# A change to a kernel

A Trainium2 kernel in raw Bass. Each change is traced through the code before it is run; then its result is given, and at the end why.

## The inputs

From the reference program:

~~~python
D_MODEL = 1024
BATCH = 1
SEQ = 512
DEPTH = 2
DEC_BATCH = 8
DEC_SEQ = 1
PAST_LEN = 2048
PAGE_SIZE = 128
HEAD_DIM = 64
N_HEADS_A = D_MODEL // 256
N_HEADS_B = D_MODEL // 256
N_HEADS_C = D_MODEL // 256
DK_B = 128
DV_B = 128
DIL_PATTERNS = ((128, 1), (512, 4), (2048, 16))
WIN_MAX = 2048
ROPE_THETA = 10000.0
CONV_K = 4
DELTA_CHUNK = 64
SB_BLOCK = 128
SB_QK_SCALE = 0.3
PEER_HEADS = 8
PEER_KEYS = 128
PEER_TOPK = 16
PEER_KEY_DIM = 128
PEER_EXPERTS = PEER_KEYS * PEER_KEYS
PEER_BLOCK = 128
RMS_EPS = 1e-6
A_W = N_HEADS_A * HEAD_DIM
B_QK = N_HEADS_B * DK_B
B_V = N_HEADS_B * DV_B
C_W = N_HEADS_C * HEAD_DIM
CONV_CH = 2 * B_QK + B_V
IN_SPLITS = (A_W, A_W, A_W, B_QK, B_QK, B_V, B_V, N_HEADS_B, N_HEADS_B, C_W, C_W, C_W)
N_IN = 3 * A_W + 2 * B_QK + 2 * B_V + 2 * N_HEADS_B + 3 * C_W
kernel_name = 'hybrid_dilated_delta_stickbreak_peer_step'
~~~

The reference program's inputs, by name, type and shape:

~~~text
x_prompt: float32 [1, 512, 1024]
x_sample: float32 [8, 1, 1024]
cache_win_k: float32 [2, 8, 2048, 4, 64]
cache_win_v: float32 [2, 8, 2048, 4, 64]
cache_sb_k: float32 [2, 160, 128, 4, 64]
cache_sb_v: float32 [2, 160, 128, 4, 64]
state_conv: float32 [2, 8, 3, 1536]
state_delta: float32 [2, 8, 4, 128, 128]
page_table: int32 [8, 16]
c_prompt: float32 [1, 1024]
c_sample: float32 [8, 1024]
w_ada: float32 [2, 1024, 6144]
b_ada: float32 [2, 6144]
norm1_g: float32 [2, 1024]
norm2_g: float32 [2, 1024]
w_in: float32 [2, 1024, 3592]
b_q_c: float32 [2, 256]
b_k_c: float32 [2, 256]
qnorm_a: float32 [2, 64]
knorm_a: float32 [2, 64]
conv_w: float32 [2, 4, 1536]
a_log: float32 [2, 4]
dt_bias: float32 [2, 4]
gnorm_b: float32 [2, 128]
w_out: float32 [2, 1024, 1024]
peer_wq: float32 [2, 1024, 1024]
peer_keys: float32 [2, 8, 2, 128, 64]
peer_u: float32 [2, 16384, 1024]
peer_v: float32 [2, 16384, 1024]
~~~

## The kernel

This version passes the check below. Parts that the changes do not touch are left out, as marked.

~~~python
from contextlib import ExitStack
import numpy as np
import concourse.bass as bass
from concourse import mybir
P = 128
D = 1024
KD = D // P
SEQ = 512
NT = SEQ // P
TILES = NT + 1
NB = 8
DEPTH = 2
HD = 64
NH = 4
AW = NH * HD
# ... lines 16 to 22 left out
PH = 8
PK = 128
TOPK = 16
EXPERTS = PK * PK
SLOTS = PH * TOPK
SROWS = PH * NB
# ... lines 29 to 31 left out
MOD = 6 * D
GBLK = 512
# ... lines 34 to 51 left out
def constants():
# ... lines 53 to 73 left out
    for window, dil in ((128, 1), (512, 4), (2048, 16)):
# ... lines 75 to 93 left out
    own = np.zeros((P, 4, NH))
# ... lines 95 to 117 left out
    def __init__(self, layer, tiles, rows=P):
        self.l, self.tiles, self.rows, self.nt = layer, tiles, rows, len(tiles)
        self.t0 = tiles[0]
        self.sample = rows == NB
        self.n = rows if self.sample else P * self.nt
        self.first = not self.sample and tiles[0] == 0
# ... lines 124 to 128 left out
        self.rows, self.x, self.sample = rows, x, sample
# ... lines 130 to 136 left out
FLUSH_AFTER = 3
# ... lines 138 to 140 left out
def build(nc, ins, outs):
    x_prompt, x_sample = ins["x_prompt"], ins["x_sample"]
    with ExitStack() as ctx:
        def sem(name):
            return ctx.enter_context(nc.semaphore(name))
        arena_cols = 53208
        AR = Arena(ctx.enter_context(nc.sbuf_tensor("arena", [P, arena_cols], F32)), arena_cols)
        ps2 = [ctx.enter_context(nc.psum_tensor(f"banks{2 * i}{2 * i + 1}", [P, 2 * GBLK], F32))[:, :] for i in range(4)]
        ps = [ps2[i // 2][:, (i % 2) * GBLK:(i % 2 + 1) * GBLK] for i in range(8)]
        MODD = [nc.dram_tensor(f"modulation{l}", [NB + 1, MOD], F32, kind="Internal").ap() for l in range(DEPTH)]
        ROWS = nc.dram_tensor("rows_of_samples", [NB, W_IN], F32, kind="Internal").ap()
        loaded = sem("loaded")
        loaded2 = sem("loaded2")
        stored = sem("stored")
        dve_own = sem("dve_own")
        act_own = sem("act_own")
        pe2act = sem("pe2act")
        act2pe = sem("act2pe")
        gathered = [sem(f"gathered{i}") for i in range(GR)]
        freed_by_dve = sem("freed_by_dve")
# ... lines 161 to 166 stand in the diff
        gated = sem("gated")
        weights_turned = sem("weights_turned")
        diag_ready = sem("diag_ready")
        flushed = sem("flushed")
        partial_sums = sem("partial_sums")
        sample_summed = sem("sample_summed")
        tokens_in_psum = sem("tokens_in_psum")
        added = sem("added")
        gain_loaded = sem("gain_loaded")
# ... lines 176 to 184 left out
        IDI = [AR.room(SLOTS).bitcast(I32) for _ in range(4)]
        GT = [AR.room(SLOTS) for _ in range(4)]
# ... lines 187 to 189 left out
        class Picks:
            def __init__(self, lists):
# ... lines 192 to 194 left out
                self.IDX = self.AI
                self.SS = AR.room(lists)
        PICKS, PICKS_S = Picks(PH), Picks(1)
        IDT = [AR.room(P).bitcast(I32) for _ in range(3)]
# ... lines 199 to 210 left out
        SC = [None, AR.room(2 * PH, PK)]
# ... lines 212 to 217 left out
        SC[0] = AR.sbuf[:, AR.at - KD * (CW_ + 8):AR.at - KD * (CW_ + 8) + 2 * PH * PK].rearrange("p (a b) -> p a b", a=2 * PH)
# ... lines 219 to 222 left out
        ident = cst("ident")
        vec, act_, pe_, sp_, pool_ = nc.vector, nc.scalar, nc.tensor, nc.sync, nc.gpsimd
# ... lines 225 to 252 left out
        def choose(l, r, lists, T, sc, index, gt, to_act, from_act, to_pe=None):
            TV, TI, TF, BV, BI, AF, BF, AI, IDX, SSP = T.TV, T.TI, T.TF, T.BV, T.BI, T.AF, T.BF, T.AI, T.IDX, T.SS
# ... lines 255 to 315 left out
            vec.tensor_tensor(IDX[0:r], AF[0:r], BF[0:r], ALU.add).then_inc(dve_own, 1)
            vec.wait_ge(dve_own, 1).then_inc(dve_own, -1)
            if to_pe is not None:
                vec.sem_inc(to_pe, 1)
            vec.tensor_copy(index[0:r], IDX[0:r])
            g3 = gt[0:r].rearrange("p (h k) -> p h k", h=lists)
            vec.tensor_tensor(g3, BV[0:r], bc(BV[0:r, :, 0], 2, TOPK), ALU.subtract).then_inc(to_act, 1)
            yield
            vec.wait_ge(from_act, 1).then_inc(from_act, -1)
            vec.tensor_reduce(SSP[0:r], g3, AX, ALU.add).then_inc(dve_own, 1)
            vec.wait_ge(dve_own, 1).then_inc(dve_own, -1)
            vec.reciprocal(SSP[0:r], SSP[0:r]).then_inc(dve_own, 1)
            vec.wait_ge(dve_own, 1).then_inc(dve_own, -1)
# ... lines 329 to 334 stand in the diff
            m = Room()
            nt, n_ = u.nt, u.n
            AR.at = WK
            BT_at = AR.at
            m.BT = AR.room(CC, n_ + 3)
            BT_end = AR.at
            PZ_at = AR.at
            m.PZ = AR.room(nt, NH * DK)
            m.BA = AR.room(nt, 8)
# ... lines 344 to 349 left out
            rest = AR.at
# ... lines 351 to 356 left out
            AR.at = rest
            m.HT = AR.room(KD, n_ + NB)
# ... lines 359 to 414 left out
        def sample_room(u, base, limit):
# ... lines 416 to 429 left out
            rest = AR.at
# ... lines 431 to 471 left out
            rooms = [AR.room(AW) for _ in range(NB)]
# ... lines 473 to 496 left out
        def lane(tag, ps):
# ... lines 498 to 507 left out
            pe2dve = sem("pe2dve_" + tag)
# ... lines 509 to 511 left out
            dve2act = sem("dve2act_" + tag)
            act2dve = sem("act2dve_" + tag)
# ... lines 514 to 520 left out
            paged = [sem(f"{tag}_paged{i}") for i in range(2 if tag == "sample" else 0)]
            half_landed = [sem(f"{tag}_half_landed{i}") for i in range(4 if tag == "sample" else 0)]
            half_free = [sem(f"{tag}_half_free{i}") for i in range(2 if tag == "sample" else 0)]
# ... lines 524 to 526 left out
            def modulate(l, W, width, begin=0, end=MOD):
# ... lines 528 to 562 left out
                def pe():
                    for t in range(ticks):
                        n = t
                        if n < chunks:
                            pe_.wait_ge(w_landed[n % ring], 16).then_inc(w_landed[n % ring], -16)
                            if n >= 2:
                                pe_.wait_ge(dve_free, 1).then_inc(dve_free, -1)
                            for k in range(KD):
                                last = pe_.matmul(ps[n % 2][0:R9, 0:width], CT[:, k, :], W[n % ring][:, k, :], start=(k == 0), stop=(k == KD - 1))
                            last.then_inc(pe2dve, 1)
                        if t == ticks - 1:
                            pe_.wait_ge(dve_free, 2).then_inc(dve_free, -2)
                        yield
                def dve():
                    for t in range(ticks):
                        n = t - 1
                        if 0 <= n < chunks:
                            vec.wait_ge(pe2dve, 1).then_inc(pe2dve, -1)
                            vec.sem_inc(w_used, 1)
                            want = 32 if gain(n) else 16
                            vec.wait_ge(k_landed[n % 2], want).then_inc(k_landed[n % 2], -want)
                            if n >= 2:
                                vec.wait_ge(v_landed[n % 2], 16).then_inc(v_landed[n % 2], -16)
                            vec.tensor_tensor(MT[n % 2], ps[n % 2][0:R9, 0:width], BA[n % 2], ALU.add).then_inc(dve_own, 1)
                            vec.wait_ge(dve_own, 1).then_inc(dve_own, -1)
                            vec.sem_inc(dve_free, 1)
                            if gain(n):
                                vec.scalar_tensor_tensor(MT[n % 2], MT[n % 2], 1.0, NG[n % 2], ALU.add, ALU.mult).then_inc(dve_own, 1)
                                vec.wait_ge(dve_own, 1).then_inc(dve_own, -1)
                            vec.sem_inc(dve2sp, 1)
                        yield
                AR.at = mark
                return ticks, {"sp": sp, "pe": pe, "dve": dve}
            def norm(u, shift, H, HT, SEG, SQ, SMALL, ahead):
                r, nt = u.rows, u.nt
                SS, RS = SMALL[0:r, 0:nt], SMALL[0:r, 8:8 + nt]
# ... lines 599 to 604 left out
                def act():
                    for t in range(ticks):
                        if t == 0:
# ... lines 608 to 612 left out
                            act_.activation(RS, RS, ACT.Exp, scale=-0.5).then_inc(act2dve, 1)
# ... lines 614 to 620 left out
                def dve():
                    for t in range(ticks):
                        i = t - 1
                        if i == 0:
                            vec.wait_ge(act2dve, 1).then_inc(act2dve, -1)
                            vec.wait_ge(loaded, 16).then_inc(loaded, -16)
                        if 0 <= i < nt:
                            h = H[i][0:r, :]
                            vec.scalar_tensor_tensor(h, X[0:r, u.tiles[i], :], RS[:, i:i + 1], SEG[0:r, D:2 * D], ALU.mult, ALU.mult).then_inc(dve_own, 1)
                            vec.wait_ge(dve_own, 1).then_inc(dve_own, -1)
                            vec.tensor_tensor(h, h, SEG[0:r, 0:D], ALU.add).then_inc(dve2pe, 1)
                        yield
                def pe():
                    for t in range(ticks):
                        i = t - 2
                        if 0 <= i < nt:
                            pe_.wait_ge(dve2pe, 1).then_inc(dve2pe, -1)
                            for half in range(2):
                                for j in range(4):
                                    k = half * 4 + j
                                    last = pe_.transpose(ps[2 * (i % 2) + half][:, j * P:j * P + r], H[i][0:r, k * P:(k + 1) * P], ident[0:r, 0:r])
                                last.then_inc(pe2act, 1)
                        yield
# ... lines 644 to 649 left out
            def project(u, m, s=None):
# ... lines 651 to 666 left out
                T = m.TMP
# ... lines 668 to 810 left out
                def dve():
                    for t in range(ticks):
                        if t < pairs:
                            vec.tensor_tensor(m.SQ[t], channels(t), channels(t), ALU.mult).then_inc(dve2pe, 1)
                        if t == pairs and u.last:
                            vec.tensor_copy(m.LC, TAIL.rearrange("p c j -> p j c")).then_inc(dve2pe, 1)
                        j = t - pairs - 3
                        if 0 <= j < pairs:
                            k = channels(j)
                            vec.wait_ge(act2dve, 1).then_inc(act2dve, -1)
                            vec.scalar_tensor_tensor(k, k, DK ** -0.5 if j < pairs // 2 else 1.0, m.RN[j], ALU.mult, ALU.mult)
                        yield
                def pe():
                    for t in range(ticks):
                        j = t - 1
                        if 0 <= j < pairs:
                            pe_.wait_ge(dve2pe, 1).then_inc(dve2pe, -1)
                            for i in range(2):
                                last = pe_.matmul(ps[j][:, i * n_:(i + 1) * n_], cst("ones"), m.SQ[j][:, i, :], start=True, stop=True)
                            last.then_inc(pe2act, 1)
                        if j == pairs and u.last:
                            pe_.wait_ge(dve2pe, 1).then_inc(dve2pe, -1)
                            pe_.transpose(ps[4][0:(KW - 1) * CC, 0:P], m.LC.rearrange("p j c -> p (j c)"), ident).then_inc(pe2act, 1)
                        yield
# ... lines 835 to 862 left out
            def heads(u, m):
# ... lines 864 to 868 left out
                SS = m.HSS[0:r, 0:nt * 8].rearrange("p (t h) -> p t h", t=nt)
# ... lines 870 to 957 left out
                def pe():
                    for t in range(ticks):
                        if t in (1, 3) and not u.sample:
                            pe_.wait_ge(dve2pe, 1).then_inc(dve2pe, -1)
                            if t == 3:
                                pe_.wait_ge(act2pe, 1).then_inc(act2pe, -1)
                            for i in range(4):
                                for j in range(nt):
                                    last = pe_.transpose(ps[i][:, j * P:(j + 1) * P], (m.QKC if t == 1 else m.QKA)[:, j, i * P:(i + 1) * P], ident)
                                last.then_inc(pe2act, 1)
                        if t == ticks - 1 and not u.sample:
                            pe_.wait_ge(act2pe, 1).then_inc(act2pe, -1)
                        yield
# ... lines 971 to 1008 left out
                def dve():
                    for t in range(ticks):
                        k = t - 6
                        if 0 <= k < len(items):
                            i, h = items[k]
                            vec.wait_ge(pe2dve, 1).then_inc(pe2dve, -1)
                            vec.reciprocal(m.DEN[:, k:k + 1], m.DEN[:, k:k + 1]).then_inc(dve_own, 1)
                            vec.wait_ge(dve_own, 1).then_inc(dve_own, -1)
                            vec.tensor_scalar(m.O[:, i, h * HD:(h + 1) * HD], ps[4 + k % 2][:, 0:HD], m.DEN[:, k:k + 1], None, ALU.mult).then_inc(dve2pe, 1)
                        k = t - 1
                        if 0 <= k < len(items):
                            w = width(k)
                            vec.wait_ge(scores_ready, 1).then_inc(scores_ready, -1)
                            vec.tensor_tensor(m.SM[k % 3][:, 0:w], ps[k % 2][:, 0:w], cst("log_count")[:, SEQ - w:SEQ], ALU.add).then_inc(dve_own, 1)
                            vec.wait_ge(dve_own, 1).then_inc(dve_own, -1)
                            vec.sem_inc(dve_free, 1)
                            vec.tensor_reduce(m.NM[:, k:k + 1], m.SM[k % 3][:, 0:w], AX, ALU.max, negate=True).then_inc(dve2act, 1)
                        yield
# ... lines 1027 to 1041 left out
            def attend_c(u, m):
# ... lines 1043 to 1119 left out
                def dve():
                    for t in range(ticks):
                        k = t - 2
                        if 0 <= k < len(items):
                            h, j = items[k]
                            w = width(j)
                            vec.wait_ge(act2dve, 1).then_inc(act2dve, -1)
                            sp_t = m.SP[h % len(m.SP)][j]
                            i_ = vec.scalar_tensor_tensor(sp_t[:, 0:w], ps[k % 3][:, 0:w], 0.0, m.E1[k % 3][:, 0:w], ALU.max, ALU.add)
                            if j == 0:
                                i_.then_inc(dve_own, 1)
                                vec.wait_ge(dve_own, 1).then_inc(dve_own, -1)
                                for ks in (per_head - 1, per_head - 2):
                                    own = part(m.SP[h % len(m.SP)], ks)[:, 0:P]
                                    i_ = vec.tensor_tensor(own, own, cst("strict_upper"), ALU.mult)
                            i_.then_inc(dve2pe, 1)
                        yield
# ... lines 1137 to 1231 left out
            def delta_inverse(u, m):
# ... lines 1233 to 1265 left out
                def dve():
                    for t in range(ticks):
                        n = (t - 5) // 2
                        if t >= 5 and t % 2 == 1 and n < len(rounds):
                            v, i = rounds[n]
                            vec.wait_ge(pe2dve, 1).then_inc(pe2dve, -1)
                            if v == 0:
                                vec.tensor_tensor(H4(m.R[:, i, :]), bc(ident, 1, NH), H4(ps[n % 2][:, :]), ALU.subtract)
                                vec.tensor_tensor(H4(m.T[:, i, :]), bc(ident, 1, NH), H4(m.LM[n % 2]), ALU.subtract).then_inc(dve_own, 1)
                                vec.wait_ge(dve_own, 1).then_inc(dve_own, -1)
                            else:
                                vec.tensor_tensor(m.R[:, i, :], m.R[:, i, :], ps[2 + n % 2][:, :], ALU.subtract)
                                vec.tensor_tensor(m.T[:, i, :], m.T[:, i, :], ps[4 + n % 2][:, :], ALU.subtract)
                        n = (t - 1) // 2
                        if t % 2 == 1 and n < len(rounds):
                            v, i = rounds[n]
                            vec.tensor_tensor(H4(m.LM[n % 2]), H4(m.L[:, i, :]), bc(cst("levels")[:, v * P:(v + 1) * P], 1, NH), ALU.mult).then_inc(dve2pe, 1)
                        yield
                return ticks, {"pe": pe, "dve": dve, "act": act}
            def delta_scan(u, m):
                nt = u.nt
                U, WT = m.L, m.T
                first = nt + 1
                ticks = first + 4 * nt + 1
                def pe():
                    for t in range(ticks):
# ... lines 1292 to 1297 left out
                        if t >= first and i < nt and phase == 0:
# ... lines 1299 to 1303 left out
                            last.then_inc(pe2dve, 1)
                        if t >= first and i < nt and phase == 2:
# ... lines 1306 to 1312 left out
                            last.then_inc(pe2dve, 1)
# ... lines 1314 to 1326 left out
                def dve():
                    for t in range(ticks):
                        if t == 0:
                            if u.first:
                                vec.memset(S, 0.0).then_inc(dve2pe, 1)
                            else:
                                vec.sem_inc(dve2pe, 1)
                        i, phase = (t - first) // 4, (t - first) % 4
                        if t >= first and i < nt and phase == 1:
                            vec.wait_ge(pe2dve, 1).then_inc(pe2dve, -1)
                            vec.tensor_tensor(m.VN, U[:, i, :], ps[4][:, :], ALU.subtract).then_inc(dve2pe, 1)
                        if t >= first and i < nt and phase == 3:
                            vec.wait_ge(pe2dve, 1).then_inc(pe2dve, -1)
# ... lines 1340 to 1355 left out
            def gated_norm(u, m, ahead):
# ... lines 1357 to 1359 left out
                SS = m.NSS[0:r, 0:nt * NH]
# ... lines 1361 to 1366 left out
                def act():
                    for t in range(ticks):
                        if t == 1:
                            act_.wait_ge(dve2act, 1).then_inc(dve2act, -1)
                            rsqrt(SS, SS, 1.0 / DK).then_inc(act2dve, 1)
                        yield
                def dve():
                    for t in range(ticks):
                        if t == 0:
                            vec.tensor_tensor(SQ, o, o, ALU.mult).then_inc(dve_own, 1)
                            vec.wait_ge(dve_own, 1).then_inc(dve_own, -1)
                            vec.tensor_reduce(SS, SQ.rearrange("p t (h e) -> p (t h) e", h=NH), AX, ALU.add).then_inc(dve2act, 1)
                        if t == 2:
                            for i in range(nt):
                                vec.tensor_tensor(by_head(m.PZ[0:r], i), by_head(m.PZ[0:r], i), bc(m.GN[0:r], 1, NH), ALU.mult)
                            vec.wait_ge(act2dve, 1).then_inc(act2dve, -1)
                            for i in range(nt):
                                last = vec.tensor_tensor(by_head(o, i), by_head(o, i), bc(SS[:, i * NH:(i + 1) * NH], 2, P), ALU.mult)
                            last.then_inc(dve_own, 1)
                            vec.wait_ge(dve_own, 1).then_inc(dve_own, -1)
                            vec.tensor_tensor(o, o, m.PZ[0:r], ALU.mult)
                        yield
# ... lines 1389 to 1391 left out
            def out_projection(u, m):
                r, nt, n_ = u.rows, u.nt, u.n
                groups = [(j, i) for j in range(4) for i in range(nt)]
                first = nt + 1
# ... lines 1396 to 1410 left out
                def pe():
                    for t in range(ticks):
# ... lines 1413 to 1419 left out
                        if 0 <= g < len(groups):
# ... lines 1421 to 1430 left out
                            last.then_inc(pe2dve, 1)
# ... lines 1432 to 1443 left out
                def dve():
                    for t in range(ticks):
                        g = t - first - 1
                        if 0 <= g < len(groups):
                            j, i = groups[g]
                            c = slice(j * CW_, (j + 1) * CW_)
                            x = X[0:r, u.tiles[i], c]
                            if g == 0:
                                vec.wait_ge(loaded, 16).then_inc(loaded, -16)
                            vec.wait_ge(pe2dve, 1).then_inc(pe2dve, -1)
                            if i == nt - 1:
                                vec.sem_inc(w_used, 1)
                            vec.tensor_tensor(m.TM[g % 2][0:r, :], bank(g)[0:r, 0:CW_], m.GP1[0:r, c], ALU.mult).then_inc(dve_own, 1)
                            vec.wait_ge(dve_own, 1).then_inc(dve_own, -1)
                            vec.sem_inc(dve_free, 1)
                            vec.tensor_tensor(x, x, m.TM[g % 2][0:r, :], ALU.add)
                        yield
# ... lines 1461 to 1469 left out
            def queries(u, m):
                r, nt, n_ = u.rows, u.nt, u.n
                first = PH + 3
# ... lines 1473 to 1484 left out
                def pe():
                    for t in range(ticks):
                        if t == 0:
                            pe_.wait_ge(loaded2, 16 * PH).then_inc(loaded2, -16 * PH)
# ... lines 1489 to 1516 left out
                def act():
                    for t in range(ticks):
# ... lines 1519 to 1523 left out
                        if 0 <= h < PH:
                            act_.wait_ge(pe2act, 1).then_inc(pe2act, -1)
                            if h % 2 == 1:
                                act_.sem_inc(w_used, 1)
# ... lines 1528 to 1537 left out
            def queries_sample(u, m):
# ... lines 1539 to 1544 left out
                def dve():
                    for t in range(ticks):
                        if t == 0:
                            vec.memset(m.QZ, 0.0).then_inc(dve2act, 1)
                        yield
                def pe():
                    for t in range(ticks):
                        if t == 0:
                            pe_.wait_ge(loaded2, 16 * PH).then_inc(loaded2, -16 * PH)
# ... lines 1554 to 1557 left out
                        if 0 <= h < PH:
# ... lines 1559 to 1562 left out
                            for k in range(KD):
                                last = pe_.matmul(ps[0][:, h * NB:(h + 1) * NB], m.W[h // 2][:, k, (h % 2) * P:(h % 2 + 1) * P], m.HT[:, k, 0:NB],
                                                  start=(k == 0), stop=(k == KD - 1))
                            if h == PH - 1:
                                last.then_inc(pe2act, 1)
                        if t == PH + 3:
                            pe_.wait_ge(act2pe, 1).then_inc(act2pe, -1)
                            for x in range(2):
                                for h in range(PH):
                                    last = pe_.matmul(ps[x][0:SROWS, 0:P], m.QZ[x * HD:(x + 1) * HD, h * SROWS:(h + 1) * SROWS],
                                                      m.KK[x * HD:(x + 1) * HD, h, :], start=(h == 0), stop=(h == PH - 1))
                                last.then_inc(pe2act, 1)
                        yield
                def act():
                    for t in range(ticks):
# ... lines 1578 to 1581 left out
                        if t == PH + 2:
                            act_.wait_ge(pe2act, 1).then_inc(pe2act, -1)
                            act_.sem_inc(w_used, 4)
                            act_.wait_ge(dve2act, 1).then_inc(dve2act, -1)
                            own = m.QZ.rearrange("p (h e) -> p h e", e=SROWS + NB)[:, :, 0:NB]
                            act_.copy(own, ps[0][:, 0:PH * NB].rearrange("p (h b) -> p h b", b=NB)).then_inc(act2pe, 1)
                        if t == PH + 4:
                            act_.wait_ge(pe2act, 2).then_inc(pe2act, -2)
                            for x in range(2):
# ... lines 1591 to 1611 stand in the diff
                            vec.sem_inc(chosen, 1)
                        yield
                def act():
                    gt = GT_S[0:SROWS] if u.sample else GT[u.sets + i]
                    for t in range(ticks):
                        if t == CHOOSE_YIELDS:
                            act_.wait_ge(dve2act, 1).then_inc(dve2act, -1)
                            act_.activation(gt, gt, ACT.Exp).then_inc(act2dve, 1)
                        if t == after and u.sample:
                            act_.wait_ge(pe2act, 1).then_inc(pe2act, -1)
                            act_.copy(H2S[0:SROWS, 0:GBLK], ps[0][0:SROWS, :])
                            act_.copy(H2S[0:SROWS, GBLK:D], ps[1][0:SROWS, :]).then_inc(act2dve, 1)
                        yield
                def pe():
                    for t in range(ticks):
                        if t == 0 and u.sample:
                            for half in range(2):
# ... lines 1629 to 1639 stand in the diff
                l = u.l
                NP_ = NB * NH
                pair = lambda a: a.rearrange("p (b h) -> p b h", h=NH)
                beta, eg = m.BG[:, :, 0:NH], m.BG[:, :, NH:8]
                sd4 = m.SD.rearrange("p (b h) v -> p b h v", h=NH)
                base = 12
                ahead = 3
                ticks = base + 8 + 3
                def sp():
# ... lines 1649 to 1665 left out
                def act():
                    for t in range(-ahead, ticks):
                        if t == -2:
                            act_.wait_ge(pe2act, 1).then_inc(pe2act, -1)
                            act_.copy(m.DB[0:NB, 0:GBLK], ps[0][0:NB, :])
                            act_.copy(m.DB[0:NB, GBLK:2 * GBLK], ps[1][0:NB, :]).then_inc(act2pe, 1)
                        if t == 0:
                            act_.wait_ge(pe2act, 1).then_inc(pe2act, -1)
                            act_.copy(m.DB[0:NB, 2 * GBLK:3 * GBLK], ps[0][0:NB, :]).then_inc(act2sp, 1)
                            act_.activation(m.BE8[0:NB, NH:8], m.G[0:NB, 1, 0, :], ACT.Exp)
                            act_.copy(m.BE8[0:NB, 0:NH], m.G[0:NB, 0, 0, :]).then_inc(act2pe, 1)
                        if t == 3:
                            act_.wait_ge(dve2act, 1).then_inc(dve2act, -1)
                            act_.activation(m.QKV, m.CV, ACT.Silu).then_inc(act2dve, 1)
                        if t == 6:
                            act_.wait_ge(pe2act, 1).then_inc(pe2act, -1)
                            rsqrt(m.RNS, ps[0][:, 208:272], 1.0).then_inc(act2dve, 1)
                        yield
                def pe():
                    for t in range(-ahead, ticks):
# ... lines 1686 to 1691 left out
                        if t == 1:
# ... lines 1693 to 1699 left out
                            last.then_inc(pe2dve, 1)
# ... lines 1701 to 1703 left out
                        if t == 8:
# ... lines 1705 to 1709 left out
                            last.then_inc(pe2dve, 1)
                        if t == 10:
# ... lines 1712 to 1714 left out
                            last.then_inc(pe2dve, 1)
                        k = t - base - 1
                        if 0 <= k < 8:
                            pe_.wait_ge(dve2pe, 1).then_inc(dve2pe, -1)
                            pe_.matmul(ps[1 - k % 2][:, :], cst("ones"), m.DGS[k % 2].rearrange("p a b -> p (a b)"), start=True, stop=True).then_inc(pe2dve, 1)
                        yield
                def dve():
                    for t in range(-ahead, ticks):
                        if t == 2:
                            vec.wait_ge(pe2dve, 1).then_inc(pe2dve, -1)
# ... lines 1725 to 1737 left out
                            i_.then_inc(dve2act, 1)
                        if t == 4:
                            vec.wait_ge(act2dve, 1).then_inc(act2dve, -1)
                            qk = m.QKV[:, 0:8, :].rearrange("p c b -> p (c b)")
                            vec.tensor_tensor(m.SQS, qk, qk, ALU.mult).then_inc(dve2pe, 1)
                        if t == 7:
                            vec.wait_ge(act2dve, 1).then_inc(act2dve, -1)
# ... lines 1745 to 1755 left out
                        if t == 9:
                            vec.wait_ge(pe2dve, 1).then_inc(pe2dve, -1)
# ... lines 1758 to 1768 left out
                        if t == 11:
                            vec.wait_ge(pe2dve, 1).then_inc(pe2dve, -1)
# ... lines 1771 to 1776 left out
                        if 0 <= k < 8:
                            vec.wait_ge(pe2dve, 1).then_inc(pe2dve, -1)
# ... lines 1779 to 1784 left out
                        if 0 <= k < 8:
                            vec.tensor_tensor(m.DGS[k % 2], bc(ident, 1, 4), bc(m.VVS[:, 4 * k:4 * k + 4], 2, P), ALU.mult).then_inc(dve2pe, 1)
                        yield
                return ahead + ticks, {"sp": sp, "pe": pe, "act": act, "dve": dve}
            def windows_sample(u, m):
# ... lines 1790 to 1796 left out
                late = mid + 7
                ticks = late + NB + 3
                def load(dst, what, b, done):
# ... lines 1800 to 1803 left out
                    own = outs[f"win_{what}_sample"][l, b, 0].rearrange("h e -> (h e)").partition_broadcast(3)
                    sp_.dma_start(dst[0:3, 3, 0:AW], own).then_inc(done, 16)
# ... lines 1806 to 1823 left out
                def pe():
                    for t in range(ticks):
# ... lines 1826 to 1830 left out
                        if t == mid:
                            pe_.wait_ge(act_free, 2).then_inc(act_free, -2)
                            pe_.wait_ge(dve2pe, 1).then_inc(dve2pe, -1)
                            pe_.transpose(ps[0][:, 0:P], m.Z, ident).then_inc(pe2dve, 1)
                        if t == mid + 2:
                            pe_.wait_ge(dve2pe, 1).then_inc(dve2pe, -1)
                            pe_.matmul(ps[1][0:1, 0:P], m.MX[:, 0:1], ident, start=True, stop=True).then_inc(pe2dve, 1)
                        if t == mid + 4:
                            pe_.wait_ge(dve2pe, 1).then_inc(dve2pe, -1)
                            pe_.matmul(ps[0][:, 0:NB * NH], cst("ones", 1), m.MB, start=True, stop=True).then_inc(pe2dve, 1)
# ... lines 1841 to 1849 left out
                        if 0 <= b < NB:
# ... lines 1851 to 1856 left out
                            last.then_inc(pe2dve, 1)
                        yield
                def act():
                    for t in range(ticks):
                        b = t - 1
                        if 0 <= b < NB:
                            act_.wait_ge(pe2act, 1).then_inc(pe2act, -1)
                            if b >= 2:
                                act_.wait_ge(dve2act, 1).then_inc(dve2act, -1)
                            act_.mul(m.QB[b % 2], ps[b % 2][:, 0:AW], HD ** -0.5).then_inc(act_own, 1)
                            act_.wait_ge(act_own, 1).then_inc(act_own, -1)
                            act_.sem_inc(act_free, 1)
                            act_.sem_inc(act2dve, 1)
                        if t == mid + 6:
                            act_.wait_ge(dve2act, 3).then_inc(dve2act, -3)
# ... lines 1872 to 1876 left out
                def dve():
                    for t in range(ticks):
# ... lines 1879 to 1885 left out
                        if 0 <= b < NB:
                            vec.wait_ge(act2dve, 1).then_inc(act2dve, -1)
# ... lines 1888 to 1891 left out
                            vec.sem_inc(k_used, 1)
                            vec.sem_inc(dve2act, 1)
# ... lines 1894 to 1899 left out
                        if t == mid + 1:
                            vec.wait_ge(pe2dve, 1).then_inc(pe2dve, -1)
                            vec.tensor_reduce(m.MX[:, 0:1], ps[0][:, 0:P], AX, ALU.max).then_inc(dve2pe, 1)
                        if t == mid + 3:
                            vec.wait_ge(pe2dve, 1).then_inc(pe2dve, -1)
                            vec.tensor_reduce(m.MB.rearrange("p (b h) -> p b h", b=NB),
                                              ps[1][0:1, 0:P].rearrange("p (b s h) -> p b h s", b=NB, s=ns), AX, ALU.max).then_inc(dve2pe, 1)
                        if t == mid + 5:
                            vec.wait_ge(pe2dve, 1).then_inc(pe2dve, -1)
                            mb = ps[0][:, 0:NB * NH].rearrange("p (b h) -> p b h", b=NB)
                            vec.tensor_tensor(z4(m.WZ), z4(m.Z), bc(mb, 2, ns), ALU.subtract).then_inc(dve2act, 1)
                        b = t - late - 1
                        if 0 <= b < NB:
                            vec.wait_ge(pe2dve, 1).then_inc(pe2dve, -1)
                            vec.sem_inc(v_used, 1)
# ... lines 1915 to 1920 left out
            def sticks_sample(u, m):
# ... lines 1922 to 1968 left out
                def pe():
                    for t in range(ticks):
# ... lines 1971 to 1984 left out
                        if 0 <= n < HALVES:
# ... lines 1986 to 1995 left out
                            last.then_inc(half_free[0] if half == 0 else pe2dve, 1)
# ... lines 1997 to 2003 left out
                def act():
                    for t in range(ticks):
                        if t < NB // 2:
                            for b in (2 * t, 2 * t + 1):
# ... lines 2008 to 2010 left out
                                act_.sem_inc(act_free, 1)
                                act_.sem_inc(query_ready, 1)
                        if t == keys + 2:
                            act_.wait_ge(dve2act, 1).then_inc(dve2act, -1)
# ... lines 2015 to 2018 left out
                            act_.activation(m.WS, m.WS, ACT.Ln, bias=1.0).then_inc(act2dve, 1)
# ... lines 2020 to 2032 left out
                def dve():
                    for t in range(ticks):
# ... lines 2035 to 2042 left out
                        if n >= 0 and n % 2 == 0 and n // 2 < NB:
                            b = n // 2
                            vec.wait_ge(pe2dve, 1).then_inc(pe2dve, -1)
                            vec.sem_inc(half_free[1], 1)
                            vec.tensor_tensor(m.OD[b], ps[b % 2][0:NH, 0:AW], cst("head_diag", NH), ALU.mult).then_inc(dve2pe, 1)
                        if t == keys + 3:
                            vec.wait_ge(act2dve, 1).then_inc(act2dve, -1)
# ... lines 2050 to 2064 left out
                        if 0 <= h < keys:
# ... lines 2066 to 2075 left out
                            vec.sem_inc(half_free[half], 1)
                            if h == keys - 1:
                                vec.sem_inc(dve2act, 1)
# ... lines 2079 to 2089 left out
            def after_lane(it, stages):
                def waits(eng):
                    def program():
                        eng.wait_ge(it.stage_over, 4 * stages)
# ... lines 2094 to 2103 left out
            def walk(stages, number, name, eng):
                for ticks, programs, _ in stages:
                    steps = 0
# ... lines 2107 to 2116 left out
                    eng.sem_inc(stage_over, 1)
                    yield
                    eng.wait_ge(stage_over, 4 * number)
            def sample_norm(u, m, HT):
                return norm(u, 0, m.H1, HT[:, :, 2 * P:2 * P + NB], m.SEG, m.SQJ, m.SMALL, lambda: None)
            def token_mixers(u, m, s=None):
# ... lines 2123 to 2129 left out
                again = norm(u, 3, e.H, e.HT, e.SEG, e.SQJ, e.SMALL, lambda: keys_ahead(u, e))
                if u.sample:
                    delta, windows = paced(delta_sample(u, m), 80), paced(windows_sample(u, m), 80)
                    cached = paced(sticks_sample(u, sticks), 170)
                    return [paced(heads(u, m), 14)] + ([cached, delta, windows] if u.l == 0 else [delta, windows, cached]) + [
                            paced(gated_norm(u, e, first_w_out), 6), paced(out_projection(u, e), 30), paced(again, 8),
                            paced(queries_sample(u, e), 35), paced(choose_tile(u, e), 20)]
                begin = norm(u, 0, m.H1, m.HT, m.SEG, m.SQJ, m.SMALL, first_w)
                before = [paced(sample_norm(s.u, m, m.HT), 8)] if s is not None and s.normed is None else []
                return before + [paced(begin, 14), paced(project(u, m, s), 120 if s else 102), paced(unit_lengths(u, m), 31), paced(heads(u, m), 19),
                        paced(attend_a(u, m), 18 + 6 * u.t0), paced(attend_c(u, m), 41 + 20 * u.t0), paced(delta_chunks(u, m), 30),
                        paced(delta_inverse(u, m), 64), paced(delta_scan(u, m), 18), paced(gated_norm(u, e, first_w_out), 9),
                        paced(out_projection(u, e), 36), paced(again, 14), paced(queries(u, e), 40),
                        paced(choose_tile(u, e, 0), 59), paced(choose_tile(u, e, 1), 59)]
# ... lines 2144 to 2149 stand in the diff
            for which in plan:
                next(programs[which])
            for left in programs.values():
                for _ in left:
                    assert False, "steps are left"
        def paced(stage, length):
            ticks, programs = stage
            return ticks, programs, length
        def when(stages, lo, hi):
            whole = sum(length for _, _, length in stages)
            at, times = 0.0, []
            for ticks, _, length in stages:
# ... lines 2162 to 2169 left out
        def experts(phases, last=False):
            walked = []
            for phase in phases:
                rows = [(lo + (hi - lo) * (n // 4 + 1) / (b.n // 4), i, n, which, b) for i, (which, b, rows, lo, hi) in enumerate(phase) for n in rows]
                walked += [(which, b, n) for _, _, n, which, b in sorted(rows, key=lambda row: row[:3])]
            batches = [b for phase in phases for which, b, rows, _, _ in phase if which == "v" and rows[0] == 0]
            for phase in phases:
# ... lines 2177 to 2191 left out
            for b in batches:
                first = [rows for phase in phases for which, other, rows, _, _ in phase if which == "u" and other is b][0]
# ... lines 2194 to 2220 left out
            for b in batches:
# ... lines 2222 to 2233 left out
                own = [step for step, row in enumerate(walked) if row == ("u", b, b.ahead)][0]
# ... lines 2235 to 2238 left out
            steps = len(walked) + FLUSH_AFTER
            at_step = lambda step: walked[step] if step < len(walked) else ("", None, None)
            token = lambda n: n % 4 * QUAD + n // 4
            def pool():
                for step, (which, b, n) in enumerate(walked):
                    if which == "u" and n == 0:
                        pool_.wait_ge(chosen_sample if b.sample else chosen, 1).then_inc(chosen_sample if b.sample else chosen, -1)
# ... lines 2246 to 2271 left out
            def dve():
                gain_here = False
                def flush(b, first):
# ... lines 2275 to 2288 left out
                    vec.sem_inc(flushed, 1)
                    vec.tensor_tensor(b.x, b.x, ACC[0:r, :], ALU.add).then_inc(dve_own, 1)
                    vec.wait_ge(dve_own, 1).then_inc(dve_own, -1)
                    vec.sem_inc(added, 1)
                for step in range(steps):
# ... lines 2294 to 2298 left out
                    if which == "u":
# ... lines 2300 to 2306 left out
                        if n == b.n - 1:
                            vec.wait_ge(freed_by_dve, owners[g][1])
                            vec.sem_inc(dots_done, 1)
                    for done in batches:
                        if step == done.begin_at + 1:
# ... lines 2312 to 2315 left out
                            if done.sample:
# ... lines 2317 to 2320 left out
                                vec.tensor_reduce(SELECT, ident.rearrange("p (j r) -> p r j", j=4)[:, 0:NB, :], AX, ALU.add).then_inc(dve_own, 1)
                                vec.wait_ge(dve_own, 1).then_inc(dve_own, -1)
                            vec.sem_inc(gated, 1)
# ... lines 2324 to 2377 left out
            def pe():
                for step in range(steps):
                    which, b, t = at_step(step)
                    for done in batches:
                        if not done.sample and step == done.turn_at:
# ... lines 2383 to 2387 left out
                            pe_.transpose(ps[6][:, 0:P], done.AV, ident).then_inc(weights_turned, 1)
# ... lines 2389 to 2419 left out
        def spread(stage, it, stages, lo, hi):
            ticks, programs = stage
            def begun(eng, program):
                def steps():
                    eng.wait_ge(it.stage_over, 4 * stages)
                    yield
                    yield from program()
                return steps
            engines = {"sp": sp_, "pe": pe_, "act": act_, "dve": vec}
            return ([lo + (hi - lo) * (n + 1) / (ticks + 1) for n in range(ticks + 1)],
                    {name: begun(engines[name], program) for name, program in programs.items()})
        def window(of_prompt, of_sample, phases, meanwhile=([], {})):
            steps, programs = experts(phases, not of_prompt) if phases else (0, {})
# ... lines 2433 to 2453 left out
        def block_of(windows):
# ... lines 2455 to 2475 left out
        def tile_batch(u, i):
            b = Batch(u.l, SLOTS, P, u.H[i], IDI[u.sets + i], u.IDT[i], GT[u.sets + i], ident, P, X[:, u.tiles[i], :], False)
            b.part = i
            b.y = outs["y_prompt"][0].rearrange("(t p) d -> p t d", p=P)[:, u.tiles[i], :]
# ... lines 2480 to 2482 left out
        units = [Unit(l, tiles) for l in range(DEPTH) for tiles in ([0, 1], [2, 3])]
        samples = [Unit(l, [NT], NB) for l in range(DEPTH)]
        for k, u in enumerate(units):
            u.sets = 2 * (k % 2)
            u.H = [H2[(2 * k + i) % 3] for i in range(2)]
            u.IDT = [IDT[(2 * k + i) % 3] for i in range(2)]
        LP, LS, LM = lane("prompt", ps[0:6]), lane("sample", ps[6:8]), lane("modulation", ps[0:2])
        AR.at = IDLE_at
        early = LP.modulate(0, [AR.room(KD, GBLK) for _ in range(4)], GBLK, 0, 2 * D)
        AR.at = IDLE_at + 4864
        rest = LS.modulate(0, [AR.room(KD, GBLK) for _ in range(2)], GBLK, 2 * D, MOD)
# ... lines 2494 to 2508 stand in the diff
            all_of = lambda which, b, lo=0.0, hi=1.0: (which, b, range(b.n), lo, hi)
# ... lines 2510 to 2523 stand in the diff
                of_sample = [paced(LS.after_lane(LP, LP.walked), 1), paced(LS.rows_back(samples[1], rooms[1][0]), 4)] + LS.token_mixers(samples[1], rooms[1])
                expert_windows.append(window([], [(of_sample, 0.0, 0.8)], phases[:-1] + [[all_of("v", b), all_of("u", s, 0.65, 1.0)], [all_of("v", s)]]))
        block_of(expert_windows)
        with nc.Block() as block:
            @block.sync
            def _(sp):
                sp.dma_start(outs["y_sample"].rearrange("b s d -> (b s) d"), X[0:NB, NT, :]).then_inc(stored, 16)
                sp.wait_ge(stored, 16 * (NT + 1)).then_inc(stored, -16 * (NT + 1))
_INS = ["x_prompt", "x_sample", "cache_win_k", "cache_win_v", "cache_sb_k", "cache_sb_v", "state_conv", "state_delta",
# ... lines 2533 to 2541 left out
def kernel(**inputs):
# ... lines 2543 to 2552 left out
    for name, shape in _OUTS:
        outs[name] = nc.dram_tensor(f"out_{name}_dram", shape, _mybir.dt.from_np(_np.dtype("float32")), kind="ExternalOutput").ap()
# ... lines 2555 to 2557 left out
~~~

## The check

Each version is built for the chip and then run in the instruction-level simulator with its race detector on. The run must end, and the outputs must be finite and agree with the reference within bounds. A version can fail by a data race, a semaphore race, a deadlock, NaN or inf, wrong values, a read of memory that it has not written, or a refusal by the build. The simulator fills memory that was never written with NaN and refuses most reads of bytes that still belong to an earlier tile. The race detector takes semaphore waits and drains, with what follows from them, as order. Queue order serves between TensorE's matmuls and transposes, except in the row-tile case below; on another engine it does not order a compute instruction's write after an earlier compute instruction's read, whatever the distance. It also counts as data races, when nothing orders them, two engines on one PSUM bank and 32-partition quadrant, reads included; two matmuls from different row tiles of one tiling mode into one bank and quadrant; and two Pool instructions in which different Q7 cores both read or both write the same 16 partitions, the cores being counted from each operand's start partition. A wait on an engine's compute instruction covers its earlier compute instructions. Most reads of SBUF or PSUM bytes last written under another tensor's name are refused, padding included.

## Change 1, to the kernel above

~~~diff
--- before.py
+++ after.py
@@ -161,6 +161,7 @@
         freed_by_pe = sem("freed_by_pe")
         chosen = sem("chosen")
         chosen_sample = sem("chosen_sample")
+        index_ready = sem("index_ready")
         dots_done = sem("dots_done")
         cleared = sem("cleared")
         gelu_done = sem("gelu_done")
@@ -329,6 +330,7 @@
             vec.tensor_tensor(g3, g3, bc(SSP[0:r], 2, TOPK), ALU.mult).then_inc(dve_own, 1)
             vec.wait_ge(dve_own, 1).then_inc(dve_own, -1)
         CHOOSE_YIELDS = 14
+        DELTA_CHUNKS = 6
         class Room:
             pass
         def prompt_room(u):
@@ -1591,21 +1593,23 @@
                                 act_.copy(m.SCS[0:SROWS, x, :], ps[x][0:SROWS, 0:P])
                         yield
                 return ticks, {"sp": sp, "pe": pe, "act": act, "dve": dve}
-            def choose_tile(u, m, i=0):
+            def choose_tile(u, m, i=0, apart=False):
                 ticks = CHOOSE_YIELDS + 3
                 after = CHOOSE_YIELDS + 2
                 def dve():
                     if u.sample:
                         steps = choose(u.l, SROWS, 1, PICKS_S, m.SCS, IDI_S, GT_S, dve2act, act2dve)
                     else:
-                        steps = choose(u.l, P, PH, PICKS, SC[i], IDI[u.sets + i], GT[u.sets + i], dve2act, act2dve, dve2pe)
+                        steps = choose(u.l, P, PH, PICKS, SC[i], IDI[u.sets + i], GT[u.sets + i], dve2act, act2dve, None if apart else dve2pe)
                     for t in range(ticks):
                         if t != CHOOSE_YIELDS:
                             next(steps, None)
                         if t == after and u.sample:
                             vec.wait_ge(act2dve, 1).then_inc(act2dve, -1)
                             vec.sem_inc(chosen_sample, 1)
-                        if t == after and not u.sample:
+                        if t == after and apart:
+                            vec.sem_inc(index_ready, 1)
+                        if t == after and not u.sample and not apart:
                             vec.wait_ge(pe2dve, 1).then_inc(pe2dve, -1)
                             vec.tensor_copy(u.IDT[i], ps[2][:, 0:P]).then_inc(dve_own, 1)
                             vec.wait_ge(dve_own, 1).then_inc(dve_own, -1)
@@ -1629,11 +1633,25 @@
                                 last = pe_.matmul(ps[half][0:SROWS, :], cst("replicate", NB), m.H[0][0:NB, half * GBLK:(half + 1) * GBLK],
                                                   start=True, stop=True)
                             last.then_inc(pe2act, 1)
-                        if t == CHOOSE_YIELDS and not u.sample:
+                        if t == CHOOSE_YIELDS and not u.sample and not apart:
                             pe_.wait_ge(dve2pe, 1).then_inc(dve2pe, -1)
                             pe_.transpose(ps[2][:, 0:P], PICKS.IDX, ident).then_inc(pe2dve, 1)
                         yield
                 return ticks, {"dve": dve, "act": act, "pe": pe}
+            def turn_index(u, i):
+                def pe():
+                    pe_.wait_ge(index_ready, 1).then_inc(index_ready, -1)
+                    pe_.transpose(ps[2][:, 0:P], PICKS.IDX, ident).then_inc(pe2dve, 1)
+                    yield
+                    yield
+                def dve():
+                    yield
+                    vec.wait_ge(pe2dve, 1).then_inc(pe2dve, -1)
+                    vec.tensor_copy(u.IDT[i], ps[2][:, 0:P]).then_inc(dve_own, 1)
+                    vec.wait_ge(dve_own, 1).then_inc(dve_own, -1)
+                    vec.sem_inc(chosen, 1)
+                    yield
+                return 2, {"dve": dve, "pe": pe}
             def pick(b):
                 return ident[0:NB, b:b + 1].broadcast_to([NB, P])
             def delta_sample(u, m):
@@ -2144,6 +2162,7 @@
             it = Room()
             it.modulate, it.token_mixers, it.walk, it.ps, it.walked = modulate, token_mixers, walk, ps, 0
             it.sample_norm, it.rows_back, it.after_lane, it.after_experts, it.stage_over = sample_norm, rows_back, after_lane, after_experts, stage_over
+            it.choose_tile, it.turn_index = choose_tile, turn_index
             return it
         tables = [ins[n].rearrange("l e d -> (l e) d") for n in ("peer_u", "peer_v")]
         def merge(plan, **programs):
@@ -2494,15 +2513,15 @@
         assert AR.at + 6 * GBLK <= IDLE_end
         AR.at = WK
         tiles = [AR.room(KD, GBLK) for _ in range(2)]
-        late = spread(LM.modulate(1, tiles, GBLK), LP, LP.walked + 14, 0.797, 0.985)
+        late = spread(LM.modulate(1, tiles, GBLK), LP, LP.walked + 14, 0.887, 0.985)
         block_of([window([paced(early, 35)], [], [])])
         rooms = [sample_room(samples[0], IDLE_at, IDLE_end), sample_room(samples[1], LAST_at, arena_cols)]
         own, m = Room(), prompt_room(units[0])
         own.u, own.m, own.normed = samples[0], rooms[0][0], (LS.stage_over, 4)
         rest_of_samples = [paced(LS.after_lane(LP, LP.walked + 2), 2)] + LS.token_mixers(samples[0], rooms[0])
-        block_of([window(LP.token_mixers(units[0], m, own),
-                         [([paced(LS.sample_norm(samples[0], rooms[0][0], m.HT), 8)], 0.0, 0.02), ([paced(rest, 50)], 0.02, 0.23),
-                          (rest_of_samples, 0.237, 1.0)], [], late)])
+        block_of([window(LP.token_mixers(units[0], m, own)[:-1],
+                         [([paced(LS.sample_norm(samples[0], rooms[0][0], m.HT), 8)], 0.0, 0.022), ([paced(rest, 50)], 0.022, 0.256),
+                          (rest_of_samples, 0.264, 1.0)], [], late)])
         expert_windows = []
         for k, u in enumerate(units):
             a, b = (tile_batch(u, i) for i in range(2))
@@ -2510,14 +2529,18 @@
             phases = [[all_of("u", a)], [("u", b, range(HEAD), 0.0, 1.0)], [all_of("v", a)], [("u", b, range(HEAD, b.n), 0.0, 1.0)], [all_of("v", b)]]
             if k == 0:
                 s = sample_batch(0)
-                phases = [[all_of("u", s)], [all_of("u", a), all_of("v", s, 0.3, 0.6)]] + phases[1:]
+                phases = [[all_of("u", s)], [all_of("u", a), all_of("v", s, 0.3, 0.6)], [all_of("v", a)], [all_of("u", b)], [all_of("v", b)]]
             if k < 3:
                 own = None
                 if k == 2:
                     own = Room()
                     own.u, own.m, own.normed = samples[1], rooms[1][0], None
                 first = [paced(LP.after_experts(Walked.batches), 1)] if k > 0 else []
-                expert_windows.append(window(first + LP.token_mixers(units[k + 1], prompt_room(units[k + 1]), own), [], phases))
+                stages, meanwhile = first + LP.token_mixers(units[k + 1], prompt_room(units[k + 1]), own), ([], {})
+                if k == 0:
+                    stages.insert(DELTA_CHUNKS + 1, paced(LP.turn_index(u, 1), 2))
+                    meanwhile = spread(LM.choose_tile(u, None, 1, True), LP, LP.walked, 0.29, 0.465)
+                expert_windows.append(window(stages, [], phases, meanwhile))
             else:
                 s = sample_batch(1)
                 LS.ps[:] = ps[0:2]
~~~

### Trace

1. Hunks, in order.
 - New semaphore `index_ready`; new constant `DELTA_CHUNKS = 6`.
 - `choose_tile` gains `apart`: with it, no `dve2pe`, no transpose, no copy, and `index_ready` is raised at tick 16.
 - New stage `turn_index`: PE transposes `PICKS.IDX` into `ps[2]`, DVE copies to `u.IDT[i]`, then `chosen`.
 - Both functions are exported on the lane.
 - `late`, and the sample fractions, are rescaled; the first prompt window drops its last stage, `choose_tile(units[0], 1)`.
 - In window k = 0, phases become u s; u a with v s; v a; u b; v b. `turn_index` is inserted at index 7 and the second choice runs as `meanwhile` from 0.29 to 0.465.

2. Rescaled fractions. The first window has stage lengths 14+120+31+19+18+41+30+64+18+9+36+14+40+59+59 = 572, now 513. `late`: 0.797·572 = 455.9, 0.887·513 = 455.0. Queries end at 454, and `LP.walked + 14` is the early stage plus 13, which ends with queries. Sample: 0.237·572 = 135.6, 0.264·513 = 135.4, after project ends at 134. The rest of `modulate` ends at about 131 either way. The positions are kept, and the waits are on counts that still get reached.

3. Insert index. For k = 0, `first` is empty and `own` is None, so `before` is empty. Indices: begin 0, project 1, unit_lengths 2, heads 3, attend_a 4, attend_c 5, delta_chunks 6. Index 7 puts the turn between delta_chunks and delta_inverse.

4. Times in window k = 0, `t0` = 2: 14+102+31+19+30+81+30+2+64+18+9+36+14+40+59+59 = 608. attend_a runs 166 to 196, attend_c 196 to 277, delta_chunks 277 to 307, turn 307 to 309. The choice has 17 ticks plus the opening wait, so 18 steps; program tick t sits at 0.29 + 0.175·(t+2)/18. Tick 0 is at about 188, tick 13 at 265, tick 14 at 271, tick 15 at 276.8, tick 16 at 282.7.

5. Does the choice mix its `dve2act` and `act2dve` with those of the same lane's running stages? This is the sharpest question, but the choice is `LM.choose_tile`, which closes over the modulation lane's semaphores.
 - Ticks 0 to 12 use only DVE work and `dve_own`, which each printed use drains before a yield.
 - Tick 13 raises `dve2act` at 265, in attend_c. The printed attend_c DVE body raises only `dve_own` and `dve2pe`; it never raises `dve2act`. ACT's wait at 271 therefore has one possible source.
 - `act2dve` is waited by attend_c once per item, at ticks 2 onward. With four heads and two pairs of key blocks there would be 8 items, the last at tick 9.
 - The Exp at ACT needs `dve2act` from tick 13, at fraction 69/81 = 0.85 of attend_c. Item waits ahead of that in DVE's queue are already spent. After the last item come the remaining PE and ACT ticks of the stage, whose number is left out. Output work fills them, so item waits ending before 0.85 is likely but not printed.
 - The DVE wait at 276.8 stands before the stage edge at 277, so delta_chunks' exchanges begin behind it. The modulation lane's own semaphores close the question.

6. Missing tick: `next(steps)` is skipped at t = 14, so 14 calls run at 0 to 13 and reach the yield after `to_act`; tick 15 waits `from_act`. ACT's wait is at tick 14. The exchange is ordered as before.

7. `index_ready`: one increment at DVE 282.7, one wait on PE at 307. `IDX` was written with `.then_inc(dve_own, 1)` and waited long before, so the transpose reads finished data. `PICKS` is next written by unit 1's choice, far later; DVE has waited `pe2dve` after the transpose by then, which closes the write-after-read.

8. Bank 2 in `turn_index`. Earlier users are in delta_chunks, later in delta_inverse (`ps[2 + n % 2]`). `walk` has `eng.sem_inc(stage_over, 1)` and `eng.wait_ge(stage_over, 4 * number)` around each stage. DVE's copy is waited through `dve_own` before its stage increment. The Trainium skill's page on PSUM warns that two engines on one bank and quadrant collide; here the stage edges separate them. `pe2dve` is raised once and taken once. Both programs yield twice, matching `ticks` 2.

9. Operands: the transpose is the earlier one, moved. `u.IDT[1]` is `IDT[1]`; unit 1 uses `IDT[2]` and `IDT[0]`. `IDI[1]` and `GT[1]` differ from unit 1's 2 and 3. `m=None` is touched only under `u.sample`.

10. `SC[1]` must now survive into the next window. It is its own `AR.room(2 * PH, PK)`, unlike `SC[0]`, which aliases weight space. Its next writer is unit 1's queries, after the choice. Moving tile 1 rather than tile 0 fits this. The position of `WK` is left out, but a named room before it is not shown as reused.

11. Does an expert step wait for `chosen` ahead of its increment in DVE's queue? Pool waits at u b, n = 0. With 128 rows per pass and about 16 sample rows each way, u b starts near 16+144+128 = 288 of about 547 steps, 0.527. `chosen` is raised by 309/608 = 0.508. DVE has the increment queued before its first wait on b's rows. The old order with HEAD rows of b before v a would have come at about 0.29, too early; the new phases avoid it.

12. v a directly after u a: the passing phases already run v b directly behind the last u b rows, with the same `gated` and `weights_turned` code. `batches` stays s, a, b. `chosen` is raised a then b, taken a then b; the count cannot be met by the wrong batch, since a's wait is spent first in Pool's queue and `IDI[0]` was ready before b's increment.

13. Weighing: no certain fault appears. The riskiest access is the `act2dve` wait at 276.8, closed by the modulation lane's own semaphores; `chosen` has a margin of about 0.02 of the window. The forecast is a pass.

Verdict before the run: it passes the check (chance of passing: 80 in 100).

### Result

The version passed the check. It also gave the right result on a Trainium2 chip.

## Why change 1 passed

A near version deadlocked:

~~~text
DeadlockException: Deadlock detected!
simulate(): machine quiescent with 5 timeline(s) still parked — deadlock:
  Core 0: PE is stuck at I-3267 (Drain, just after kernel.py:722): stage_over_prompt (Sem164) is 8 and must be >= 12. ACT I-4804 (Drain, just after kernel.py:181) would add 1, but comes 18 instructions after I-4787, where ACT is stuck; 247 more instructions would add to it.
  Core 0: PL is stuck at I-226 (EventSemaphore, just before kernel.py:1984): stage_over_sample (Sem197) is 8 and must be >= 16. ACT I-4787 (Drain, just before kernel.py:757) would add 1, but ACT is stuck at it; 83 more instructions would add to it.
[cut]
~~~

From that version to this one:

~~~diff
--- before.py
+++ after.py
@@ -2521,6 +2521,6 @@
         rest_of_samples = [paced(LS.after_lane(LP, LP.walked + 2), 2)] + LS.token_mixers(samples[0], rooms[0])
         block_of([window(LP.token_mixers(units[0], m, own)[:-1],
-                         [([paced(LS.sample_norm(samples[0], rooms[0][0], m.HT), 8)], 0.0, 0.02), ([paced(rest, 50)], 0.02, 0.23),
-                          (rest_of_samples, 0.237, 1.0)], [], late)])
+                         [([paced(LS.sample_norm(samples[0], rooms[0][0], m.HT), 8)], 0.0, 0.022), ([paced(rest, 50)], 0.022, 0.256),
+                          (rest_of_samples, 0.264, 1.0)], [], late)])
         expert_windows = []
         for k, u in enumerate(units):
~~~

The weak point is `rest_of_samples`. It opens with `LS.after_lane(LP, LP.walked + 2)`, whose program is `eng.wait_ge(it.stage_over, 4 * stages)`. With the early stage walked, that asks for 4·(1+2) = 12, which is reached only when four engines have closed `project`. Each engine has one instruction stream, so the wait must be placed behind that engine's own share of `project`.

Dropping the last stage shortens the window from 572 to 513, and `project` still ends at 14+120 = 134. The new 0.264 puts the wait at 135.4. The near version kept 0.237, which is 121.6, inside `project`.

Its message fits. PE finds `stage_over_prompt` at 8 and needs 12. ACT's next increment of it, I-4804, comes 18 instructions after I-4787, where ACT is stuck. That ACT is parked on the same threshold is likely; the cut text does not print its condition. PL, waiting for `stage_over_sample` at 16, is downstream: I-4787 itself would add to it.

The rule comes from the code and the message: a wait placed before the same engine's own contribution to its count never ends. The near version on a chip: not run.

The trace in hindsight. Step 2 decided the case: 0.264·513 = 135.4 against the end of `project` at 134. It closed with counts that "still get reached" without saying that each engine's own increment must stand ahead of its wait, and it did not compute the unscaled 0.237·513 = 121.6. Step 13 then named the `act2dve` wait as riskiest, not this margin of about 1.4.

Steps 5, 6, 8, 10 and 11 lean on left-out lines: the tick count of `attend_c`, the earlier yields of `choose`, the bank use of `delta_chunks`, the room around `SC`, and the expert gathers. The pass settles those doubts for the simulator, and the right result on the chip for that run.

To carry over. When a stage is removed from a schedule placed by fractions of total length, recompute each fraction and check that every cross-lane wait still falls behind the same engine's own increments of the semaphore it waits on.
